# A change to a kernel

A Trainium2 kernel in Tile. Each change is traced through the code before it is run; then its result is given, and at the end why.

## The inputs

From the reference program:

~~~python
D_MODEL = 1024
BATCH = 1
SEQ = 256
DEPTH = 2
MIX_WIDTH = D_MODEL
CONV_WIDTH = MIX_WIDTH // 2
CONV_GROUPS = 4
CONV_WIN = 31
DN_WIDTH = MIX_WIDTH - CONV_WIDTH
DN_HEADS = 4
DN_HEAD_DIM = DN_WIDTH // DN_HEADS
SHORT_CONV = 4
CHUNK = 64
D_FF_DENSE = 2816
N_EXPERTS = 8
TOP_K = 2
D_FF_EXPERT = 3584
N_DENSE = (DEPTH + 1) // 2
N_MOE = DEPTH // 2
DEEPNORM_ALPHA = (2 * DEPTH) ** 0.25
DEEPNORM_BETA = (8 * DEPTH) ** -0.25
LN_EPS = 1e-5
RMS_EPS = 1e-6
L2_EPS = 1e-6
IN_SIZES = (CONV_WIDTH, CONV_WIDTH, DN_WIDTH, DN_WIDTH, DN_WIDTH, DN_WIDTH, DN_HEADS, DN_HEADS)
IN_COLS = sum(IN_SIZES)
IN_SPLITS = tuple(int(s) for s in np.cumsum(IN_SIZES)[:-1])
kernel_name = "hybrid_conformer_deltanet_deepnorm_moe"
_drawn_inputs = setup_inputs
def setup_inputs(seed: int = 0) -> dict:
    key = jax.random.key(seed)
    ks = jax.random.split(key, 24)
    f32 = jnp.float32
    nrm = lambda k, shape, scale: jax.random.normal(k, shape, f32) * scale
    dt = jnp.exp(jax.random.uniform(ks[8], (DEPTH, DN_HEADS), f32, np.log(1e-3), np.log(1e-1)))
    return {
        "x": nrm(ks[0], (BATCH, SEQ, D_MODEL), 1.0),
        "w_in": nrm(ks[1], (DEPTH, D_MODEL, IN_COLS), D_MODEL ** -0.5),
        "conv_dw_w": nrm(ks[2], (DEPTH, CONV_WIN, CONV_WIDTH), CONV_WIN ** -0.5),
        "conv_dw_b": nrm(ks[3], (DEPTH, CONV_WIDTH), 0.02),
        "conv_ln_g": 1.0 + nrm(ks[4], (DEPTH, CONV_WIDTH), 0.02),
        "conv_ln_b": nrm(ks[5], (DEPTH, CONV_WIDTH), 0.02),
        "short_conv_w": nrm(ks[6], (DEPTH, SHORT_CONV, 3 * DN_WIDTH), SHORT_CONV ** -0.5),
        "a_log": jnp.log(jax.random.uniform(ks[7], (DEPTH, DN_HEADS), f32, 1.0, 16.0)),
        "dt_bias": dt + jnp.log(-jnp.expm1(-dt)),
        "out_norm_g": 1.0 + nrm(ks[9], (DEPTH, DN_HEAD_DIM), 0.02),
        "w_out": nrm(ks[10], (DEPTH, MIX_WIDTH, D_MODEL), MIX_WIDTH ** -0.5 * DEEPNORM_BETA),
        "ln_mix_g": 1.0 + nrm(ks[11], (DEPTH, D_MODEL), 0.02),
        "ln_mix_b": nrm(ks[12], (DEPTH, D_MODEL), 0.02),
        "ffn_w_gate": nrm(ks[13], (N_DENSE, D_MODEL, D_FF_DENSE), D_MODEL ** -0.5),
        "ffn_w_up": nrm(ks[14], (N_DENSE, D_MODEL, D_FF_DENSE), D_MODEL ** -0.5),
        "ffn_w_down": nrm(ks[15], (N_DENSE, D_FF_DENSE, D_MODEL), D_FF_DENSE ** -0.5 * DEEPNORM_BETA),
        "router_w": nrm(ks[16], (N_MOE, D_MODEL, N_EXPERTS), D_MODEL ** -0.5),
        "moe_w_gate": nrm(ks[17], (N_MOE, N_EXPERTS, D_MODEL, D_FF_EXPERT), D_MODEL ** -0.5),
        "moe_w_up": nrm(ks[18], (N_MOE, N_EXPERTS, D_MODEL, D_FF_EXPERT), D_MODEL ** -0.5),
        "moe_w_down": nrm(ks[19], (N_MOE, N_EXPERTS, D_FF_EXPERT, D_MODEL), D_FF_EXPERT ** -0.5 * DEEPNORM_BETA),
        "ln_ffn_g": 1.0 + nrm(ks[20], (DEPTH, D_MODEL), 0.02),
        "ln_ffn_b": nrm(ks[21], (DEPTH, D_MODEL), 0.02),
    }
def setup_inputs(seed=0):
    import zlib
    import numpy as np
    out = dict(_drawn_inputs(seed))
    spreads = {}
    factors = {'conv_dw_b': 4.045, 'conv_ln_g': 5.105, 'conv_ln_b': 5.693, 'out_norm_g': 8.0}
    for name, (base, spread) in spreads.items():
        noise = np.random.default_rng([zlib.crc32(name.encode()), seed]).standard_normal(out[name].shape)
        drawn = base * np.exp(spread * noise) if base else spread * noise
        out[name] = __import__('jax').numpy.asarray(drawn.astype(out[name].dtype))
    for name, factor in factors.items():
        out[name] = (out[name] * factor).astype(out[name].dtype)
    return out
~~~

## The kernel

This version passes the check below. Parts that the changes do not touch are left out, as marked.

~~~python
from contextlib import ExitStack
import concourse.bass as bass
import concourse.tile as tile
from concourse import mybir
from concourse._compat import with_exitstack
F32 = mybir.dt.float32
F32R = mybir.dt.float32r
BF16 = mybir.dt.bfloat16
I32 = mybir.dt.int32
U32 = mybir.dt.uint32
AF = mybir.ActivationFunctionType
OP = mybir.AluOpType
PSUM = bass.MemoryType.PSUM
P = 128
T = 256
D = 1024
KD = 8
NH = 4
CT = 4
CW = 31
NE = 8
FF = 2816
FE = 3584
ALPHA = 4.0 ** 0.25
LEVELS = (16, 32, 64)
NPOOL = 12
# ... lines 27 to 33 stand in the diff
C_M16, C_EYE4, C_N = C_B16 + 128, C_B16 + 256, C_B16 + 384
S_DWW, S_DWB, S_LNG, S_LNB, S_SCW, S_ALOG, S_DTB = 0, 124, 128, 132, 136, 184, 188
S_N = 192
@with_exitstack
def tile_hybrid_trunk(ctx: ExitStack, tc: tile.TileContext, A: dict, out: bass.AP, stop=None):
    nc = tc.nc
    pe, act, dve, pool = nc.tensor, nc.scalar, nc.vector, nc.gpsimd
    const = ctx.enter_context(tc.tile_pool(name="const", bufs=1))
    stream = ctx.enter_context(tc.tile_pool(name="stream", bufs=2))
    acts = ctx.enter_context(tc.tile_pool(name="acts", bufs=1))
    tiny = ctx.enter_context(tc.tile_pool(name="tiny", bufs=2))
    xT = stream.tile([P, KD, T], F32, name="xT", tag="raw", bufs=RAW_BUFS)
    nc.sync.dma_start(xT, A["xt"])
    cst = stream.tile([P, C_N], F32, name="cst", tag="raw", bufs=RAW_BUFS)
    nc.scalar.dma_start(cst, A["cst"])
    small = const.tile([P, 2, S_N], F32, name="small")
    nc.scalar.dma_start(small, A["small"])
    wlog = stream.tile([P, 3, KD, 32], F32, name="wlog", tag="raw", bufs=RAW_BUFS)
    nc.scalar.dma_start(wlog, A["wlog"])
    xs = acts.tile([P, 2, D], F32, name="xs")
    nc.scalar.dma_start(xs, A["x"])
    ong = const.tile([P, 2, P], F32, name="ong")
    nc.scalar.dma_start(ong, bass.AP(tensor=A["on_g"].tensor, offset=A["on_g"].offset, ap=[[0, P], [P, 2], [1, P]]))
    keep = const.tile([P, 4, P], F32, name="keep")
    dve.tensor_copy(keep, cst[:, 0:4 * P].rearrange("p (a c) -> p a c", a=4))
    ident, triu, striu, iota = [keep[:, i] for i in range(4)]
    maskb = const.tile([P, len(LEVELS) + 3, P], BF16, name="maskb")
    dve.tensor_copy(maskb, cst[:, C_MASK:].rearrange("p (a c) -> p a c", c=P))
    mask = [maskb[:, i] for i in range(len(LEVELS))]
    b16, m16, eye4 = [maskb[:, len(LEVELS) + i] for i in range(3)]
    ident_a = const.tile([P, P], F32, name="ident_a")
    dve.tensor_scalar(ident_a, ident, ALPHA, None, op0=OP.mult)
    ones = const.tile([P, P], F32, name="ones")
    dve.memset(ones, 1.0)
    onesm = const.tile([P, P], F32, name="onesm")
    dve.memset(onesm, 1.0 / 512.0)
    eps6 = const.tile([P, 1], F32, name="eps6")
    dve.memset(eps6, 1e-6)
    identb = const.tile([P, P], BF16, name="identb")
    dve.tensor_copy(identb, ident)
    negm = const.tile([P, 2, NH, P], BF16, name="negm")
    for i, c in enumerate((C_NEGA, C_NEGL)):
# ... lines 76 to 81 stand in the diff
        h = const.tile(shape, F32R, name=name + "h")
        l = const.tile(shape, F32R, name=name + "l")
# ... lines 84 to 97 stand in the diff
        hi = stream.tile([P, 1024], F32R, name="whi", bufs=HL_BUFS)
        low = stream.tile([P, 1024], F32R, name="wlo", bufs=HL_BUFS)
        src = raw[:, i * 1024:(i + 1) * 1024]
        act.activation(hi, src, AF.Copy)
        eng.tensor_tensor(low, src, hi.bitcast(F32), op=OP.subtract)
        return hi, low
    def halves(ap, eng):
        raw = load_w(ap)
        for i in range(2):
            yield i, *split_half(raw, i, eng)
    def rsqrt(v, n, tag):
        y = tiny.tile([P, n], F32, name="rs_y" + tag)
        t = tiny.tile([P, n], F32, name="rs_t" + tag)
        dve.tensor_scalar(t.bitcast(I32), v.bitcast(I32), 1, None, op0=OP.logical_shift_right)
        dve.tensor_scalar(y.bitcast(I32), t.bitcast(I32), -1.0, float(0x5F3759DF), op0=OP.mult, op1=OP.add)
        for _ in range(3):
            dve.tensor_tensor(t, y, y, op=OP.mult)
            dve.scalar_tensor_tensor(t, t, -0.5, v, op0=OP.mult, op1=OP.mult)
            dve.scalar_tensor_tensor(y, t, 1.5, y, op0=OP.add, op1=OP.mult)
        return y
    def prod3(ps, ah, al, bh, bl, start, stop):
# ... lines 119 to 133 stand in the diff
        mv = tiny.tile([P, 2], F32, name="ln_mv")
        dve.bn_aggr(mv, st)
        v = tiny.tile([P, 1], F32, name="ln_v")
        dve.tensor_scalar(v, mv[:, 1:2], 1e-5, None, op0=OP.add)
        rstd = rsqrt(v, 1, "1")
        for hf in range(2):
            hs = slice(hf * 512, (hf + 1) * 512)
            dve.scalar_tensor_tensor(xs[:, tb, hs], rs[hf], mv[:, 0:1], gb[:, 0, hs], op0=OP.subtract, op1=OP.mult)
            dve.scalar_tensor_tensor(xs[:, tb, hs], xs[:, tb, hs], rstd, gb[:, 1, hs], op0=OP.mult, op1=OP.add)
            if last is not None:
                nc.sync.dma_start(last[:, hs], xs[:, tb, hs])
                continue
            pt = psum.tile([P, 4, P], F32, name="tr")
# ... lines 147 to 152 stand in the diff
        pl = psum.tile([32, T], F32, name="sm")
        for k in range(KD):
            prod3(pl, wh[:, k], wl[:, k], xTh[:, k], xTl[:, k], k == 0, k == KD - 1)
        ls = pl_.tile([32, T], F32, name=name + "_ls")
        dve.tensor_copy(ls, pl)
        pt = psum.tile([P, 2, 32], F32, name="sm")
        for tb in range(2):
            pe.transpose(pt[:, tb], ls[:, tb * P:(tb + 1) * P], ident[:32, :32])
        lg = pl_.tile([P, 2, 32], F32, name=name + "_lg")
        dve.tensor_copy(lg, pt)
        return lg
    def mixer(l):
        with tc.tile_pool(name="mix", bufs=1) as mx, tc.tile_pool(name="mixps", bufs=1, space=PSUM) as psum_:
            class PS:
                @staticmethod
                def tile(shape, dt, name):
# ... lines 169 to 175 stand in the diff
                return m[:, None, :].to_broadcast([P, n, P])
            def inproj(g):
                pp = psum.tile([P, 2, T], F32, name="mm")
                for hf, hi, lo in halves(A["win"][l, g], dve if g in LO_DVE else pool):
                    for m in range(2):
                        for kk in range(4):
                            k, c = 4 * hf + kk, slice(kk * 256 + m * P, kk * 256 + (m + 1) * P)
                            prod3(pp[:, m], hi[:, c], lo[:, c], xTh[:, k], xTl[:, k], k == 0 and m == 0, k == KD - 1)
                return pp
            hp = mx.tile([P, CT, T + CW - 1], F32, name="hp")
            dve.memset(hp[:, :, 0:CW - 1], 0.0)
            def glu(half, g):
                pg = inproj(g)
                sg = mx.tile([P, 2, T], F32, name="sg", tag="scacc", bufs=2)
                act.activation(sg, pg, AF.Tanh, scale=0.5)
                pv = inproj(g + 1)
                dve.scalar_tensor_tensor(hp[:, 2 * half:2 * half + 2, CW - 1:], sg, 1.0, pv, op0=OP.add, op1=OP.mult)
            def shortconv(g, base, dst):
                for half in range(2):
                    acc = mx.tile([P, 2, T], F32, name="scacc", bufs=2)
                    pp = inproj(g + half)
                    for m in range(2):
                        c = 2 * half + m
                        w = sm_[:, S_SCW + 4 * (base + c):S_SCW + 4 * (base + c) + 4]
                        act.activation(acc[:, m], pp[:, m], AF.Copy, scale=w[:, 3:4])
                        for s in (1, 2, 3):
                            dve.scalar_tensor_tensor(acc[:, m, s:], pp[:, m, :T - s], w[:, 3 - s:4 - s], acc[:, m, s:],
                                                     op0=OP.mult, op1=OP.add)
                    act.activation(dst[:, 2 * half:2 * half + 2], acc, AF.Silu)
            def logit_chain():
                lg = rowlogits(mx, psum, wlh[:, l], wll[:, l], "lg")
# ... lines 207 to 210 left out
                act.activation(eb, lg[:, :, 0:NH], AF.Exp, scale=-1.0)
                dve.tensor_tensor(ab, lg[:, :, NH:2 * NH], sm_[:, None, S_DTB:S_DTB + NH].to_broadcast([P, 2, NH]), op=OP.add)
                dve.scalar_tensor_tensor(ax, ab, -1.0, ab, op0=OP.mult, op1=OP.max)
                act.activation(ea, ax, AF.Exp, scale=-1.0)
                uu = mx.tile([P, 2, 2, NH], F32, name="uu")
                dve.tensor_scalar(uu[:, 0], eb, 1.0, None, op0=OP.add)
                dve.tensor_scalar(uu[:, 1], ea, 1.0, None, op0=OP.add)
# ... lines 218 to 220 left out
                dve.reciprocal(ru, uu)
                cr = mx.tile([P, 2, NH], F32, name="cr")
                dve.scalar_tensor_tensor(cr, uu[:, 1], -1.0, ea, op0=OP.add, op1=OP.subtract)
                dve.tensor_tensor(cr, cr, ru[:, 1], op=OP.mult)
                sp = mx.tile([P, 2, NH], F32, name="sp")
                dve.scalar_tensor_tensor(sp, ab, 0.0, lu[:, 1], op0=OP.max, op1=OP.add)
                dve.tensor_tensor(sp, sp, cr, op=OP.subtract)
                gg = mx.tile([P, 2, NH], F32, name="gg")
                dve.tensor_tensor(gg, sp, nega[:, l][:, None, :].to_broadcast([P, 2, NH]), op=OP.mult)
                pgc = psum.tile([P, 2, 2, NH], F32, name="sm")
                pe.matmul(pgc[:, 0], triu, gg, start=True, stop=True)
                pe.matmul(pgc[:, 1], ones, gg, start=True, stop=True)
# ... lines 233 to 235 left out
            kT = mx.tile([P, NH, T], F32, name="kT")
            qT = mx.tile([P, NH, T], F32, name="qT")
            vT = mx.tile([P, NH, T], F32, name="vT")
# ... lines 239 to 244 left out
            junk = mx.tile([P, NH, P], F32, name="junk", tag="dec", bufs=2)
            pks = []
            for tb in range(2):
                ts = slice(tb * P, (tb + 1) * P)
                pk = psum.tile([P, NH, P], F32, name="sm")
                for h in range(NH):
                    pe.matmul(pk[:, h], kT[:, h, ts], kT[:, h, ts], start=True, stop=True)
                    dve.scalar_tensor_tensor(junk[:, h], pk[:, h], 1.0, ident, op0=OP.mult, op1=OP.mult,
                                             accum_out=ssk[:, tb, h:h + 1])
                pks.append(pk)
# ... lines 255 to 258 left out
            dve.tensor_tensor(bA, lrk, gcum, op=OP.subtract)
            bL = mx.tile([P, 2, NH], F32, name="bL")
            dve.tensor_tensor(bL, lrk, gcum, op=OP.add)
            dve.tensor_tensor(bL, bL, lnu, op=OP.subtract)
            def decay(tb, which, col, bias):
                pd = psum.tile([P, NH, P], F32, name="sm")
# ... lines 265 to 276 left out
            Lx = mx.tile([P, NI, P], F32, name="X")
            dve.tensor_tensor(Lx, Lf, bc(m16), op=OP.mult)
            Lp = mx.tile([P, 16, NI], F32, name="Lp")
            dve.tensor_reduce(Lp.rearrange("p j i -> p i j"), Lx.rearrange("p i (b j) -> p i j b", j=16),
                              axis=mybir.AxisListType.X, op=OP.add)
# ... lines 282 to 299 left out
            for tb in range(2):
                pt = psum.tile([P, NH, P], F32, name="sm")
# ... lines 302 to 304 left out
            for lev in range(3):
                last = lev == 2
                Lm = mx.tile([P, NI, P], F32, name="Lm", bufs=2)
                pool.tensor_tensor(Lm, Lf, bc(mask[lev]), op=OP.mult)
                X = mx.tile([P, NI, P], F32, name="X")
                for tb in range(2):
                    hs = range(tb * NH, (tb + 1) * NH)
                    hsl = slice(tb * NH, (tb + 1) * NH)
                    px = psum.tile([P, NH, P], F32, name="sm")
# ... lines 314 to 316 left out
                    pe_ = psum.tile([P, NH, P], F32, name="sm")
# ... lines 318 to 321 left out
                        pd = psum.tile([P, NH, P], F32, name="sm")
# ... lines 323 to 331 left out
            for tb in range(2):
                ts = slice(tb * P, (tb + 1) * P)
                dec = decay(tb, 0, gcum, bA)
                pk = psum.tile([P, NH, P], F32, name="sm")
# ... lines 336 to 338 left out
            peg = psum.tile([P, NH, P], F32, name="sm")
# ... lines 340 to 353 left out
            for tb in range(2):
                pt = psum.tile([P, NH, P], F32, name="sm")
# ... lines 356 to 361 left out
            for tb in range(2):
                pt = psum.tile([P, NH, P], F32, name="sm")
# ... lines 364 to 366 left out
            pt = psum.tile([P, NH, P], F32, name="sm")
# ... lines 368 to 370 left out
            yTh, yTl = [[mx.tile([P, CT, T], F32R, name=n, tag=t, bufs=2 if t == "Lm" else 1) for t in ts]
                        for n, ts in (("yTh", ("Lm", "kT")), ("yTl", ("Lm", "vT")))]
            zg = mx.tile([P, 2, NH, P], F32, name="zg", tag="qT")
            def gate_out(tb, po):
# ... lines 375 to 381 left out
                pt = psum.tile([P, NH, P], F32, name="sm")
# ... lines 383 to 385 left out
                dst = (slice(None), slice(None), slice(tb * P, (tb + 1) * P))
                act.activation(yTh[1][dst], pt, AF.Copy)
                dve.tensor_tensor(yTl[1][dst], pt, yTh[1][dst].bitcast(F32), op=OP.subtract)
            u = mx.tile([P, 2, NH, P], F32, name="u", tag="Dm")
            SX = mx.tile([P, 2, NH, P], F32, name="SX", tag="X")
            S1, X2 = SX[:, 0], SX[:, 1]
            pu = psum.tile([P, NH, P], F32, name="sm")
            for h in range(NH):
                pe.matmul(pu[:, h], Em[:, h], vb[:, 0, h], start=True, stop=True)
            act.activation(u[:, 0], pu, AF.Copy)
            pS = psum.tile([P, NH, P], F32, name="sm")
            for h in range(NH):
                pe.matmul(pS[:, h], kd[:, h], u[:, 0, h], start=True, stop=True)
            act.activation(S1, pS, AF.Copy)
            px = psum.tile([P, NH, P], F32, name="sm")
            for h in range(NH):
                pe.matmul(px[:, h], kT[:, h, P:], S1[:, h], start=True, stop=True)
            for h in range(NH):
                dve.scalar_tensor_tensor(X2[:, h], px[:, h], sB[:, h:h + 1], vb[:, 1, h], op0=OP.mult, op1=OP.add)
            pu = psum.tile([P, NH, P], F32, name="sm")
            for h in range(NH):
                pe.matmul(pu[:, h], Em[:, NH + h], X2[:, h], start=True, stop=True)
            act.activation(u[:, 1], pu, AF.Copy)
            pz = [psum.tile([P, NH, P], F32, name="mm") for _ in range(2)]
            for g in range(2):
                for hf, hi, lo in halves(A["win"][l, 10 + g], pool):
                    for kk in range(2):
                        k, c = 4 * g + 2 * hf + kk, slice(kk * 512, (kk + 1) * 512)
                        for tb in range(2):
                            ts = slice(tb * P, (tb + 1) * P)
                            prod3(pz[tb].rearrange("p h c -> p (h c)"), xTh[:, k, ts], xTl[:, k, ts], hi[:, c], lo[:, c],
                                  k == 0, k == KD - 1)
            for tb in range(2):
                act.activation(zg[:, tb], pz[tb], AF.Silu)
                pool.tensor_tensor(zg[:, tb], zg[:, tb], ong[:, l][:, None, :].to_broadcast([P, NH, P]), op=OP.mult)
            po0 = psum.tile([P, NH, P], F32, name="sm")
# ... lines 422 to 424 left out
            po1 = psum.tile([P, NH, P], F32, name="sm")
# ... lines 426 to 429 left out
            cv = mx.tile([P, CT, T], F32, name="cv")
            cp = mx.tile([P, CT, T], F32, name="cp")
            for half in range(2):
                ca = psum.tile([P, 2, T], F32, name="ca")
                cs = slice(2 * half, 2 * half + 2)
                for j in range(CW - NPOOL, CW):
                    pr = cp[:, cs] if j == CW - NPOOL else mx.tile([P, 2, T], F32, name="pr", bufs=2)
                    for m in range(2):
                        c = 2 * half + m
                        act.activation(pr[:, m], hp[:, c, j:j + T], AF.Copy, scale=dwh[:, l, c * CW + j:c * CW + j + 1])
                    if j > CW - NPOOL:
                        pool.tensor_tensor(cp[:, cs], cp[:, cs], pr, op=OP.add)
                for m in range(2):
                    c = 2 * half + m
                    dve.tensor_scalar(ca[:, m], hp[:, c, 0:T], dwh[:, l, c * CW:c * CW + 1], sm_[:, S_DWB + c:S_DWB + c + 1],
                                      op0=OP.mult, op1=OP.add)
                    for j in range(1, CW - NPOOL):
                        dve.scalar_tensor_tensor(ca[:, m], hp[:, c, j:j + T], dwh[:, l, c * CW + j:c * CW + j + 1], ca[:, m],
                                                 op0=OP.mult, op1=OP.add)
                dve.tensor_tensor(cv[:, cs], ca, cp[:, cs], op=OP.add)
            pm = psum.tile([P, T], F32, name="sm")
            for c in range(CT):
                pe.matmul(pm, onesm, cv[:, c], start=(c == 0), stop=(c == CT - 1))
            dve.tensor_tensor(cv, cv, pm[:, None, :].to_broadcast([P, CT, T]), op=OP.subtract)
            csq = mx.tile([P, CT, T], F32, name="csq", tag="cp")
            act.activation(csq, cv, AF.Square)
            pvv = psum.tile([P, 2], F32, name="sm")
            for tb in range(2):
                for c in range(CT):
                    pe.matmul(pvv[:, tb:tb + 1], csq[:, c, tb * P:(tb + 1) * P], onesm[:, 0:1], start=(c == 0), stop=(c == CT - 1))
            cvar = mx.tile([P, 2], F32, name="cvar")
            dve.tensor_scalar(cvar, pvv, 1e-5, None, op0=OP.add)
            crs = rsqrt(cvar, 2, "2")
            prb = psum.tile([P, T], F32, name="sm")
            for tb in range(2):
                pe.transpose(prb[:, tb * P:(tb + 1) * P], crs[:, tb:tb + 1].to_broadcast([P, P]), ident)
            dve.tensor_tensor(cv, cv, prb[:, None, :].to_broadcast([P, CT, T]), op=OP.mult)
            for c in range(CT):
                act.activation(cv[:, c], cv[:, c], AF.Silu, scale=sm_[:, S_LNG + c:S_LNG + c + 1],
                               bias=sm_[:, S_LNB + c:S_LNB + c + 1])
            act.activation(yTh[0], cv, AF.Copy)
            dve.tensor_tensor(yTl[0], cv, yTh[0].bitcast(F32), op=OP.subtract)
# ... lines 472 to 489 stand in the diff
                @staticmethod
# ... lines 491 to 497 stand in the diff
                residual(tb, py[2 * tb:2 * tb + 2])
            hT = {}
            def gateup(f):
                pp = psum.tile([P, 2, T], F32, name="gu")
                for hf, hi, lo in halves(A["fgu"][f], dve):
                    for m in range(2):
                        for kk in range(4):
                            k, c = 4 * hf + kk, slice(kk * 256 + m * P, kk * 256 + (m + 1) * P)
                            prod3(pp[:, m], hi[:, c], lo[:, c], xTh[:, k], xTl[:, k], k == 0 and m == 0, k == KD - 1)
                sg = fx.tile([P, T], F32, name="sg")
                act.activation(sg, pp[:, 0], AF.Silu)
                dve.tensor_tensor(sg, sg, pp[:, 1], op=OP.mult)
                if f % 2 == 0:
                    hT["h"] = fx.tile([P, 2, T], F32R, name="hTh")
                    hT["l"] = fx.tile([P, 2, T], F32R, name="hTl")
                h, lo_ = hT["h"][:, f % 2], hT["l"][:, f % 2]
# ... lines 514 to 536 stand in the diff
            class PS:
                @staticmethod
# ... lines 539 to 584 stand in the diff
                pm = ex.tile([P, 2, P], F32, name="pm", bufs=2)
                for tb in range(2):
                    if base:
                        dve.tensor_scalar(pm[:, tb], iota, float(base), posm[:, tb, e:e + 1], op0=OP.add, op1=OP.is_equal)
                    else:
                        dve.tensor_scalar(pm[:, tb], iota, posm[:, tb, e:e + 1], None, op0=OP.is_equal)
                return pm
            def combine(e, pm, ysl):
                pt = psum.tile([P, 2, P], F32, name="sm")
                for tb in range(2):
                    pe.transpose(pt[:, tb], pm[:, tb], ident)
                pmT = ex.tile([P, 2, P], F32, name="pmT", bufs=2)
                dve.tensor_copy(pmT, pt)
                for tb in range(2):
                    for n in range(2):
                        pc = psum.tile([P, 512], F32, name="sm")
                        ns = slice(n * 512, (n + 1) * 512)
                        pe.matmul(pc, pmT[:, tb], ysl[:, ns], start=True, stop=True)
                        dve.scalar_tensor_tensor(acc[:, tb, ns], pc, comb[:, tb, e:e + 1], acc[:, tb, ns], op0=OP.mult, op1=OP.add)
            def dispatch(e):
                pm = onehot(e, 0)
                xh = ex.tile([P, KD, P], F32R, name="xeh", bufs=2)
# ... lines 607 to 615 stand in the diff
                return pm, xh, xl
            NJ = FE // 512
            def gateup(e, j, xh, xl):
                pg = psum.tile([P, 512], F32, name="gu")
                pu = psum.tile([P, 512], F32, name="gu")
                for kh in range(2):
                    for w, pp in (("mg", pg), ("mu", pu)):
                        for hf, hi, lo in halves(A[w][e, j, kh], dve):
                            for kk in range(2):
                                k, c = kh * 4 + hf * 2 + kk, slice(kk * 512, (kk + 1) * 512)
                                prod3(pp, xh[:, k], xl[:, k], hi[:, c], lo[:, c], k == 0, k == KD - 1)
                h = ex.tile([P, 512], F32, name="h", bufs=2)
                act.activation(h, pg, AF.Silu)
                dve.tensor_tensor(h, h, pu, op=OP.mult)
                return h
            def down(e, j, h, py):
                pt = psum.tile([P, 4, P], F32, name="sm")
                for k in range(4):
                    pe.transpose(pt[:, k], h[:, k * P:(k + 1) * P], ident)
                hh = ex.tile([P, 4, P], F32R, name="hh", bufs=2)
                hl = ex.tile([P, 4, P], F32R, name="hl", bufs=2)
                act.activation(hh, pt, AF.Copy)
                dve.tensor_tensor(hl, pt, hh.bitcast(F32), op=OP.subtract)
                for kh in range(2):
                    for kk, hi, lo in halves(A["md"][e, j, kh], dve):
                        for n in range(2):
                            c = slice(n * 512, (n + 1) * 512)
# ... lines 643 to 654 stand in the diff
                    ys[e] = [psum.tile([P, 512], F32, name="y") for _ in range(2)]
                down(e, j, h, ys[e])
                if j == NJ - 1:
                    finish(e, disp[e][0], ys[e])
            for e, j in steps:
                h = gateup(e, j, disp[e][1], disp[e][2])
                if j == NJ - 2 and e + 1 < NE:
                    disp[e + 1] = dispatch(e + 1)
                if pend:
# ... lines 664 to 674 stand in the diff
                            for tb in range(2):
                                pe.matmul(pt[:, k], xs[:, tb, (hf * 4 + k) * P:(hf * 4 + k + 1) * P], pm[:, tb], start=(tb == 0), stop=(tb == 1))
                        act.activation(xe[:, hf * 4:hf * 4 + 4], pt, AF.Copy)
                    py = [psum.tile([P, 512], F32, name="y") for _ in range(2)]
                    for j in range(NJ):
                        pg = psum.tile([P, 512], F32, name="gu")
                        pu = psum.tile([P, 512], F32, name="gu")
                        for kh in range(2):
                            for w, pp in (("mg", pg), ("mu", pu)):
                                raw = load_w(A[w][e, j, kh])
                                for kk in range(4):
                                    k = kh * 4 + kk
                                    pe.matmul(pp, xe[:, k], raw[:, kk * 512:(kk + 1) * 512], start=(k == 0), stop=(k == KD - 1))
                        h = ex.tile([P, 512], F32, name="h", bufs=2)
                        act.activation(h, pg, AF.Silu)
                        dve.tensor_tensor(h, h, pu, op=OP.mult)
# ... lines 691 to 697 stand in the diff
                            for kk in range(2):
                                for n in range(2):
                                    c = slice(kk * 1024 + n * 512, kk * 1024 + (n + 1) * 512)
                                    pe.matmul(py[n], hT[:, kh * 2 + kk], raw[:, c], start=(j == 0 and kh == 0 and kk == 0),
                                              stop=(j == NJ - 1 and kh == 1 and kk == 1))
                    finish(e, pm, py)
            for tb in range(2):
                token_ln(tb, [acc[:, tb, n * 512:(n + 1) * 512] for n in range(2)], gb, psum, last=out[tb])
    def dump():
        for tb in range(2):
            nc.sync.dma_start(out[tb], xs[:, tb])
    mixer(0)
    if stop == "mix0":
        return dump()
# ... lines 712 to 718 left out
def layout(inputs):
# ... lines 720 to 723 left out
    A = {}
    A["x"] = c(x.reshape(2, P, D).transpose(1, 0, 2))
    A["xt"] = c(x.T.reshape(KD, P, T).transpose(1, 0, 2))
    wi = g["w_in"]
    wk = wi.reshape(2, KD, P, -1).transpose(0, 2, 1, 3)
# ... lines 729 to 731 left out
    A["win"] = c(np.stack(parts, 1))
    wl = np.zeros((P, 3, KD, 32), np.float32)
    wl[:, 0:2, :, 0:8] = wk[:, :, :, 3072:3080].transpose(1, 0, 2, 3)
    wl[:, 2, :, 0:NE] = g["router_w"][0].reshape(KD, P, NE).transpose(1, 0, 2)
    A["wlog"] = wl
    wo = np.roll(g["w_out"].reshape(2, 4, 2, P, D), 2, axis=1) if DN_FIRST else g["w_out"]
    A["wout"] = c(wo.reshape(2, 4, 2, P, D).transpose(0, 1, 3, 2, 4).reshape(2, 4, P, 2048))
    fg = g["ffn_w_gate"][0].reshape(KD, P, FF // P, P).transpose(2, 1, 0, 3)
    fu = g["ffn_w_up"][0].reshape(KD, P, FF // P, P).transpose(2, 1, 0, 3)
    A["fgu"] = c(np.stack([fg, fu], 3).reshape(FF // P, P, 2048))
    A["fdn"] = c(g["ffn_w_down"][0].reshape(FF // 256, 2, P, D).transpose(0, 2, 1, 3).reshape(FF // 256, P, 2048))
    for n, s in (("mg", "moe_w_gate"), ("mu", "moe_w_up")):
        A[n] = c(g[s][0].reshape(NE, 2, 4, P, FE // 512, 512).transpose(0, 4, 1, 3, 2, 5).reshape(NE, FE // 512, 2, P, 2048))
    A["md"] = c(g["moe_w_down"][0].reshape(NE, FE // 512, 2, 2, P, D).transpose(0, 1, 2, 4, 3, 5).reshape(NE, FE // 512, 2, P, 2048))
    sm = np.zeros((P, 2, S_N), np.float32)
    sm[:, :, S_DWW:S_DWW + CT * CW] = g["conv_dw_w"].reshape(2, CW, CT, P).transpose(3, 0, 2, 1).reshape(P, 2, CT * CW)
    for s, n in ((S_DWB, "conv_dw_b"), (S_LNG, "conv_ln_g"), (S_LNB, "conv_ln_b")):
        sm[:, :, s:s + CT] = g[n].reshape(2, CT, P).transpose(2, 0, 1)
# ... lines 750 to 752 left out
    A["small"] = sm
    A["on_g"] = c(g["out_norm_g"])
    for n in ("ln_mix_g", "ln_mix_b", "ln_ffn_g", "ln_ffn_b"):
        A[n] = c(g[n])
# ... lines 757 to 765 left out
    for i, s in enumerate(LEVELS):
# ... lines 767 to 770 left out
    A["cst"] = cs
    return A
def kernel(**inputs):
# ... lines 774 to 778 left out
    out = nc.dram_tensor("out", (2, P, D), F32, kind="ExternalOutput").ap()
# ... lines 780 to 782 left out
    return r.results[0]["out"].reshape(1, T, D)
~~~

## The check

Each version is built for the chip and then run in the instruction-level simulator with its race detector on. The run must end, and the outputs must be finite and agree with the reference within bounds. A version can fail by a data race, a semaphore race, a deadlock, NaN or inf, wrong values, a read of memory that it has not written, or a refusal by the build. The simulator fills memory that was never written with NaN and refuses most reads of bytes that still belong to an earlier tile. Tile gives a tile its slot at its first write; tiles of one tag take their slots in the order in which the code first writes them, while other ready work may be reordered; a deadlock over slots is found when the kernel is built.

## Change 1, to the kernel above

~~~diff
--- before.py
+++ after.py
@@ -27,7 +27,8 @@
 LO_DVE = (0, 1)
 C_FIRST = True
 DN_FIRST = True
-RAW_BUFS = 6
+RAW_BUFS = 7
+RAW2 = 3
 HL_BUFS = 4
 C_ID, C_TRIU, C_STRIU, C_IOTA, C_NEGA, C_NEGL, C_MASK = 0, 128, 256, 384, 512, 640, 768
 C_B16 = C_MASK + 128 * len(LEVELS)
@@ -76,6 +77,7 @@
         dve.tensor_copy(negm[:, i], cst[:, c:c + P][:, None, :].to_broadcast([P, NH, P]))
     xTh = acts.tile([P, KD, T], F32R, name="xTh")
     xTl = acts.tile([P, KD, T], F32R, name="xTl")
+    hold = {}
     act.activation(xTh, xT, AF.Copy)
     dve.tensor_tensor(xTl, xT, xTh.bitcast(F32), op=OP.subtract)
     def split_small(name, src, shape):
@@ -84,14 +86,21 @@
         dve.tensor_copy(h, src)
         dve.tensor_tensor(l, src, h.bitcast(F32), op=OP.subtract)
         return h, l
-    wlh, wll = split_small("wlog", wlog, [P, 3, KD, 32])
+    wlh, wll = split_small("wlog", wlog[:, 0:2], [P, 2, KD, 32])
+    rwt = const.tile([P, KD, NE], F32, name="rwt")
+    dve.tensor_copy(rwt, wlog[:, 2, :, 0:NE])
     dwh = const.tile([P, 2, CT * CW], F32, name="dwh")
     dve.tensor_scalar(dwh, small[:, :, S_DWW:S_DWW + CT * CW], 0.5, None, op0=OP.mult)
     nega = const.tile([P, 2, NH], F32, name="nega")
     act.activation(nega, small[:, :, S_ALOG:S_ALOG + NH], AF.Exp)
     dve.tensor_scalar(nega, nega, -1.0, None, op0=OP.mult)
     def load_w(ap):
-        raw = stream.tile([P, 2048], F32, name="raw", bufs=RAW_BUFS)
+        n = hold.get("count", 0)
+        hold["count"] = n + 1
+        if "extra" in hold and n % (RAW_BUFS + RAW2) >= RAW_BUFS:
+            raw = hold["extra"].tile([P, 2048], F32, name="raw2", bufs=RAW2)
+        else:
+            raw = stream.tile([P, 2048], F32, name="raw", bufs=RAW_BUFS)
         nc.sync.dma_start(raw, ap)
         return raw
     def split_half(raw, i, eng):
@@ -119,15 +128,18 @@
         pe.matmul(ps, ah, bh, start=start, stop=False, skip_group_check=True)
         pe.matmul(ps, ah, bl, start=False, stop=False, skip_group_check=True)
         pe.matmul(ps, al, bh, start=False, stop=stop, skip_group_check=True)
-    def load_gb(g, b, l):
-        t = acts.tile([P, 2, D], F32, name="lngb")
+    def load_gb(g, b, l, own=None):
+        if own is None:
+            t = stream.tile([P, 2, D], F32, name="lngb", tag="raw", bufs=RAW_BUFS)
+        else:
+            t = own.tile([P, 2, D], F32, name="lngb")
         for i, s in enumerate((g, b)):
-            nc.scalar.dma_start(t[:, i], bass.AP(tensor=s.tensor, offset=s.offset + l * D, ap=[[0, P], [1, D]]))
+            nc.sync.dma_start(t[:, i], bass.AP(tensor=s.tensor, offset=s.offset + l * D, ap=[[0, P], [1, D]]))
         return t
     def residual(tb, rs):
         for n in range(2):
             pe.matmul(rs[n], ident_a, xs[:, tb, n * 512:(n + 1) * 512], start=True, stop=False, skip_group_check=True)
-    def token_ln(tb, rs, gb, psum, last=None):
+    def token_ln(tb, rs, gb, psum, last=None, split=True):
         st = tiny.tile([P, 2, 6], F32, name="ln_st")
         for n in range(2):
             dve.bn_stats(st[:, n], rs[n])
@@ -147,6 +159,12 @@
             for k in range(4):
                 pe.transpose(pt[:, k], xs[:, tb, (hf * 4 + k) * P:(hf * 4 + k + 1) * P], ident)
             dst = (slice(None), slice(hf * 4, hf * 4 + 4), slice(tb * P, tb * P + P))
+            if not split:
+                if hf:
+                    dve.tensor_copy(hold["xTf"][dst], pt)
+                else:
+                    act.activation(hold["xTf"][dst], pt, AF.Copy)
+                continue
             act.activation(xTh[dst], pt, AF.Copy)
             dve.tensor_tensor(xTl[dst], pt, xTh[dst].bitcast(F32), op=OP.subtract)
     def rowlogits(pl_, psum, wh, wl, name):
@@ -169,7 +187,6 @@
                     name = {"tr": "sm"}.get(name, name)
                     return psum_.tile(shape, dt, name=name, bufs={"mm": 2, "sm": 4, "ca": 2}[name])
             psum = PS
-            gb = load_gb(A["ln_mix_g"], A["ln_mix_b"], l)
             sm_ = small[:, l]
             NI = 2 * NH
             def bc(m, n=NI):
@@ -472,18 +489,27 @@
             py = [psum.tile([P, 512], F32, name=n) for n in ("mm", "mm", "ca", "ca")]
             for tb in range(2):
                 residual(tb, py[2 * tb:2 * tb + 2])
+            def oproj(k, hi, lo, tb, n):
+                yk = (1 - k // CT) if DN_FIRST else k // CT
+                ts, c = slice(tb * P, (tb + 1) * P), slice(n * 512, (n + 1) * 512)
+                prod3(py[2 * tb + n], yTh[yk][:, k % CT, ts], yTl[yk][:, k % CT, ts], hi[:, c], lo[:, c], False, k == KD - 1)
+            tail = []
             for g in range(4):
                 for hf, hi, lo in halves(A["wout"][l, g], pool):
-                    k = 2 * g + hf
-                    yk = (1 - k // CT) if DN_FIRST else k // CT
+                    if g >= 2:
+                        tail.append((2 * g + hf, hi, lo))
+                        continue
                     for tb in range(2):
-                        ts = slice(tb * P, (tb + 1) * P)
                         for n in range(2):
-                            c = slice(n * 512, (n + 1) * 512)
-                            prod3(py[2 * tb + n], yTh[yk][:, k % CT, ts], yTl[yk][:, k % CT, ts], hi[:, c], lo[:, c],
-                                  False, k == KD - 1)
-            for tb in range(2):
-                token_ln(tb, py[2 * tb:2 * tb + 2], gb, psum)
+                            oproj(2 * g + hf, hi, lo, tb, n)
+            gb = load_gb(A["ln_mix_g"], A["ln_mix_b"], l)
+            if l:
+                hold["xTf"] = acts.tile([P, KD, T], F32, name="xTf", tag="xTh")
+            for tb in range(2):
+                for n in range(2):
+                    for k, hi, lo in tail:
+                        oproj(k, hi, lo, tb, n)
+                token_ln(tb, py[2 * tb:2 * tb + 2], gb, psum, split=l == 0)
     def ffn(l):
         with tc.tile_pool(name="ffn", bufs=2) as fx, tc.tile_pool(name="ffnps", bufs=1, space=PSUM) as psum_:
             class PS:
@@ -491,7 +517,6 @@
                 def tile(shape, dt, name):
                     return psum_.tile(shape, dt, name=name, bufs={"gu": 3, "y": 4, "tr": 1}[name])
             psum = PS
-            gb = load_gb(A["ln_ffn_g"], A["ln_ffn_b"], l)
             NF = FF // P
             py = [psum.tile([P, 512], F32, name="y") for _ in range(4)]
             for tb in range(2):
@@ -514,23 +539,25 @@
                 act.activation(h, sg, AF.Copy)
                 pool.tensor_tensor(lo_, sg, h.bitcast(F32), op=OP.subtract)
                 return hT["h"], hT["l"]
-            def down(g, h, lo_, last):
-                for kk, hi, lo in halves(A["fdn"][g], dve):
-                    for tb in range(2):
-                        ts = slice(tb * P, (tb + 1) * P)
-                        for n in range(2):
-                            c = slice(n * 512, (n + 1) * 512)
-                            prod3(py[2 * tb + n], h[:, kk, ts], lo_[:, kk, ts], hi[:, c], lo[:, c],
-                                  False, last and kk == 1)
-            pend = None
-            for g in range(NF // 2):
+            def down(kk, hi, lo, h, lo_, tb, n, last):
+                ts, c = slice(tb * P, (tb + 1) * P), slice(n * 512, (n + 1) * 512)
+                prod3(py[2 * tb + n], h[:, kk, ts], lo_[:, kk, ts], hi[:, c], lo[:, c], False, last)
+            NG = NF // 2
+            hs = []
+            for g in range(NG):
                 gateup(2 * g)
-                cur = gateup(2 * g + 1)
-                if pend is not None:
-                    down(g - 1, *pend, False)
-                pend = cur
-            down(NF // 2 - 1, *pend, True)
-            for tb in range(2):
+                hs.append(gateup(2 * g + 1))
+                if 1 <= g < NG - 1:
+                    for kk, hi, lo in halves(A["fdn"][g - 1], dve):
+                        for tb in range(2):
+                            for n in range(2):
+                                down(kk, hi, lo, *hs[g - 1], tb, n, False)
+            tail = [(kk, hi, lo, *hs[g]) for g in (NG - 2, NG - 1) for kk, hi, lo in halves(A["fdn"][g], dve)]
+            gb = load_gb(A["ln_ffn_g"], A["ln_ffn_b"], l)
+            for tb in range(2):
+                for n in range(2):
+                    for i, t in enumerate(tail):
+                        down(*t, tb, n, i == 3)
                 token_ln(tb, py[2 * tb:2 * tb + 2], gb, psum)
     def moe(l):
         with tc.tile_pool(name="moe", bufs=1) as ex, tc.tile_pool(name="moeps", bufs=1, space=PSUM) as psum_:
@@ -539,46 +566,49 @@
                 def tile(shape, dt, name):
                     return psum_.tile(shape, dt, name=name, bufs={"gu": 4, "y": 2, "sm": 2}[name])
             psum = PS
-            gb = load_gb(A["ln_ffn_g"], A["ln_ffn_b"], l)
-            lg = rowlogits(ex, psum, wlh[:, 2], wll[:, 2], "rt")
+            hold["extra"] = ex
+            xTf = hold["xTf"]
+            lg = psum.tile([P, 2, NE], F32, name="sm")
+            pp = psum.tile([P, 3, NE], F32, name="sm")
             mx8 = ex.tile([P, 2, 8], F32, name="mx8")
             ix8 = ex.tile([P, 2, 8], U32, name="ix8")
-            for tb in range(2):
-                dve.max(mx8[:, tb], lg[:, tb, 0:NE])
-                dve.max_index(ix8[:, tb], mx8[:, tb], lg[:, tb, 0:NE])
             ixf = ex.tile([P, 2, 2], F32, name="ixf")
-            dve.tensor_copy(ixf, ix8[:, :, 0:2])
+            sel2 = ex.tile([P, 2, 2, NE], F32, name="sel2")
+            sel = ex.tile([P, 2, NE], F32, name="sel")
+            posm = ex.tile([P, 2, NE], F32, name="posm")
+            for tb in range(2):
+                for k in range(KD):
+                    pe.matmul(lg[:, tb], xTf[:, k, tb * P:(tb + 1) * P], rwt[:, k], start=(k == 0), stop=(k == KD - 1))
+                dve.max(mx8[:, tb], lg[:, tb])
+                dve.max_index(ix8[:, tb], mx8[:, tb], lg[:, tb])
+                dve.tensor_copy(ixf[:, tb], ix8[:, tb, 0:2])
+                for j in range(2):
+                    dve.tensor_tensor(sel2[:, j, tb], iota[:, 0:NE], ixf[:, tb, j:j + 1].to_broadcast([P, NE]), op=OP.is_equal)
+                dve.tensor_tensor(sel[:, tb], sel2[:, 0, tb], sel2[:, 1, tb], op=OP.add)
+                for j in range(tb):
+                    pe.matmul(pp[:, tb], ones, sel[:, j], start=(j == 0), stop=False)
+                pe.matmul(pp[:, tb], striu, sel[:, tb], start=(tb == 0), stop=True)
+                dve.tensor_scalar(posm[:, tb], sel[:, tb], -1e4, 1e4, op0=OP.mult, op1=OP.add)
+                dve.tensor_tensor(posm[:, tb], posm[:, tb], pp[:, tb], op=OP.add)
             dv = ex.tile([P, 2], F32, name="dv")
-            dve.tensor_tensor(dv, mx8[:, :, 1], mx8[:, :, 0], op=OP.subtract)
             gt = ex.tile([P, 2, 2], F32, name="gt")
-            act.activation(gt[:, 1], dv, AF.Exp)
-            dve.tensor_scalar(gt[:, 0], gt[:, 1], 1.0, None, op0=OP.add)
-            dve.reciprocal(gt[:, 0], gt[:, 0])
-            dve.tensor_tensor(gt[:, 1], gt[:, 1], gt[:, 0], op=OP.mult)
-            sel2 = ex.tile([P, 2, 2, NE], F32, name="sel2")
             comb = ex.tile([P, 2, NE], F32, name="comb")
-            sel = ex.tile([P, 2, NE], F32, name="sel")
             cm = ex.tile([P, 2, NE], F32, name="cm")
-            for j in range(2):
-                dve.tensor_tensor(sel2[:, j], iota[:, None, 0:NE].to_broadcast([P, 2, NE]),
-                                  ixf[:, :, j:j + 1].to_broadcast([P, 2, NE]), op=OP.is_equal)
-            dve.tensor_tensor(sel, sel2[:, 0], sel2[:, 1], op=OP.add)
-            dve.tensor_tensor(comb, sel2[:, 0], gt[:, 0][:, :, None].to_broadcast([P, 2, NE]), op=OP.mult)
-            dve.tensor_tensor(cm, sel2[:, 1], gt[:, 1][:, :, None].to_broadcast([P, 2, NE]), op=OP.mult)
-            dve.tensor_tensor(comb, comb, cm, op=OP.add)
-            pp = psum.tile([P, 3, NE], F32, name="sm")
-            pe.matmul(pp[:, 0], striu, sel[:, 0], start=True, stop=True)
-            pe.matmul(pp[:, 1], ones, sel[:, 0], start=True, stop=False)
-            pe.matmul(pp[:, 1], striu, sel[:, 1], start=False, stop=True)
-            pe.matmul(pp[:, 2], ones, sel[:, 0], start=True, stop=False)
-            pe.matmul(pp[:, 2], ones, sel[:, 1], start=False, stop=True)
-            posm = ex.tile([P, 2, NE], F32, name="posm")
-            dve.tensor_scalar(posm, sel, -1e4, 1e4, op0=OP.mult, op1=OP.add)
-            dve.tensor_tensor(posm, posm, pp[:, 0:2], op=OP.add)
             cnt = ex.tile([P, 1], F32, name="cnt")
-            dve.tensor_reduce(cnt, pp[:, 2], axis=mybir.AxisListType.X, op=OP.max)
             cnti = ex.tile([P, 1], I32, name="cnti")
-            dve.tensor_copy(cnti, cnt)
+            def gates():
+                dve.tensor_tensor(dv, mx8[:, :, 1], mx8[:, :, 0], op=OP.subtract)
+                act.activation(gt[:, 1], dv, AF.Exp)
+                dve.tensor_scalar(gt[:, 0], gt[:, 1], 1.0, None, op0=OP.add)
+                dve.reciprocal(gt[:, 0], gt[:, 0])
+                dve.tensor_tensor(gt[:, 1], gt[:, 1], gt[:, 0], op=OP.mult)
+                dve.tensor_tensor(comb, sel2[:, 0], gt[:, 0][:, :, None].to_broadcast([P, 2, NE]), op=OP.mult)
+                dve.tensor_tensor(cm, sel2[:, 1], gt[:, 1][:, :, None].to_broadcast([P, 2, NE]), op=OP.mult)
+                dve.tensor_tensor(comb, comb, cm, op=OP.add)
+                pe.matmul(pp[:, 2], ones, sel[:, 0], start=True, stop=False)
+                pe.matmul(pp[:, 2], ones, sel[:, 1], start=False, stop=True)
+                dve.tensor_reduce(cnt, pp[:, 2], axis=mybir.AxisListType.X, op=OP.max)
+                dve.tensor_copy(cnti, cnt)
             acc = ex.tile([P, 2, D], F32, name="macc")
             dve.tensor_scalar(acc, xs, ALPHA, None, op0=OP.mult)
             def onehot(e, base):
@@ -607,9 +637,10 @@
                 xl = ex.tile([P, KD, P], F32R, name="xel", bufs=2)
                 for hf in range(2):
                     pt = psum.tile([P, 4, P], F32, name="sm")
-                    for k in range(4):
-                        for tb in range(2):
-                            pe.matmul(pt[:, k], xs[:, tb, (hf * 4 + k) * P:(hf * 4 + k + 1) * P], pm[:, tb], start=(tb == 0), stop=(tb == 1))
+                    for tb in range(2):
+                        for k in range(4):
+                            pe.matmul(pt[:, k], xs[:, tb, (hf * 4 + k) * P:(hf * 4 + k + 1) * P], pm[:, tb],
+                                      start=(tb == 0 and k == 0), stop=(tb == 1), skip_group_check=True)
                     s = slice(hf * 4, hf * 4 + 4)
                     act.activation(xh[:, s], pt, AF.Copy)
                     dve.tensor_tensor(xl[:, s], pt, xh[:, s].bitcast(F32), op=OP.subtract)
@@ -643,12 +674,13 @@
                             prod3(py[n], hh[:, kh * 2 + kk], hl[:, kh * 2 + kk], hi[:, c], lo[:, c],
                                   j == 0 and kh == 0 and kk == 0, j == NJ - 1 and kh == 1 and kk == 1)
             def finish(e, pm, py):
-                ysl = ex.tile([P, D], F32, name="ysl", bufs=2)
+                ysl = ex.tile([P, D], F32, name="ysl", bufs=1)
                 for n in range(2):
                     act.activation(ysl[:, n * 512:(n + 1) * 512], py[n], AF.Copy)
                 combine(e, pm, ysl)
             steps = [(e, j) for e in range(NE) for j in range(NJ)]
             disp, ys = {0: dispatch(0)}, {}
+            gates()
             pend = None
             def do_down(e, j, h):
                 if j == 0:
@@ -664,11 +696,13 @@
                     do_down(*pend)
                 pend = (e, j, h)
             do_down(*pend)
+            gb = load_gb(A["ln_ffn_g"], A["ln_ffn_b"], l, ex)
+            del hold["extra"]
             rv = nc.values_load(cnti[0:1, 0:1], min_val=0, max_val=T)
             with tc.If(rv > P):
                 for e in range(NE):
                     pm = onehot(e, P)
-                    xe = ex.tile([P, KD, P], F32, name="xef", bufs=1)
+                    xe = ex.tile([P, KD, P], F32, name="xef", tag="xeh", bufs=2)
                     for hf in range(2):
                         pt = psum.tile([P, 4, P], F32, name="sm")
                         for k in range(4):
@@ -691,7 +725,7 @@
                         pt = psum.tile([P, 4, P], F32, name="sm")
                         for k in range(4):
                             pe.transpose(pt[:, k], h[:, k * P:(k + 1) * P], ident)
-                        hT = ex.tile([P, 4, P], F32, name="hTf", bufs=1)
+                        hT = ex.tile([P, 4, P], F32, name="hTf", tag="hh", bufs=2)
                         act.activation(hT, pt, AF.Copy)
                         for kh in range(2):
                             raw = load_w(A["md"][e, j, kh])
~~~

### Trace

1. Hunks in order.
- `RAW_BUFS` 6 to 7, `RAW2 = 3`.
- `hold` dict.
- `wlh`/`wll` shrink to `[P, 2, KD, 32]`; new `rwt` from `wlog[:, 2, :, 0:NE]`.
- `load_w` takes tag `raw2` in `ex` for 3 of every 10 loads while `hold["extra"]` is set.
- `load_gb` moves to tag `raw` (or `own`) and to `nc.sync`.
- `token_ln(split=False)` writes `hold["xTf"]`, tag `xTh` of `acts`.
- mixer: `gb` load moved; `wout` groups 2 and 3 held in `tail` (tags `whi`, `wlo`).
- ffn: the same, `tail` for `fdn` groups 9 and 10.
- moe: router into PSUM `lg` and `pp` (tag `sm`, bufs 2); `gates()` deferred until after `dispatch(0)`.
- `dispatch`: loop order and start flags; `ysl` bufs 1; `gb` in `ex`; `xe` on tag `xeh`, `hT` on tag `hh`.

2. SBUF, KiB per partition. `raw` +8; `acts` loses `lngb`, −8; `wlh`/`wll` −2; `rwt` +0.25. Mixer and ffn phases shrink by 1.75. In moe: `raw2` +24, `lngb` +8, `ysl` −4, `xef` −4, `hTf` −2, `rt_ls`/`rt_lg` −1.25, net +20.75.
Moe total: stream 56+16+16 = 88; acts `xs`, `xTh`, `xTl` 24; const about 15 (small 1.5, ong 1, keep 2, maskb 1.5, ident_a/ones/onesm 1.5, identb 0.25, negm 2, wlh/wll 4, dwh 1, rest under 0.5); `ex`: raw2 24, lngb 8, macc 8, xeh 8, xel 8, h 4, hh 4, hl 4, ysl 4, pm 2, pmT 2, small tiles about 1, giving 77. The sum is about 204 plus `tiny` (a few hundred bytes per tag), near the roughly 208 KiB usable that the Trainium skill, "SBUF — State Buffer", states.
In bytes: stream 90112; acts 24576; ex large tiles 77824; const 1536+1024+2048+1536+1536+256+2048+4096+992+256+32+4 = 15364; total 207876. The limit is about 212,800, leaving about 4,900 for `tiny` and ten small `ex` tiles, whose contents are under 1 KiB. It fits narrowly; padding is the unknown.

3. Mixer `tail`. Do four held halves exceed `HL_BUFS = 4`? g=2 and g=3 give k=4,5,6,7: four `whi` and four `wlo`. Their slots come from k=0..3, whose `oproj` readers are all written before the tail. Four of four slots, no cycle. `stop` falls on k=7, the last entry for each `py`.

4. `gb` on tag `raw`. `[P, 2, D]` fp32 is 8 KiB, the size of `raw`. It is written after the last `wout` load and lives until `token_ln(1)` ends. The next phase's loads can use the other six slots, and `gb`'s slot frees after `token_ln`, which needs no later load. This closes.

5. `xTf` on tag `xTh`, bufs 1. At l=1 its first write waits for the release of `xTh`. The last readers are `inproj`, `rowlogits` and the `pz` products, all written earlier. After that, moe reads only `xTf` and `xs`; `last=out[tb]` hits `continue` before any transposed copy. `xTf` is written for hf=0,1 and tb=0,1, covering all of `[P, 8, 256]` before the router reads.

6. ffn `tail`. NG = 11. The loop runs `down` for g−1 = 0..8; `tail` holds groups 9 and 10, four halves again. `hs[9]` and `hs[10]` use both `hTh`/`hTl` slots of `fx` (bufs 2). `hs[10]` needs the slot of `hs[8]`, whose `down` is written at g=9, before `gateup(20)`. `hs[9]` takes the slot of `hs[7]`, read at g=8. `i == 3` marks the last product. The slot order holds.

7. Router flags. `lg[:, 0]` starts at k=0; `lg[:, 1]` starts after that group ends and clears bits only, data stay. `pp[:, 0]`: one matmul with start. `pp[:, 1]`: `ones` with start, `striu` with `start=(tb == 0)` false, so it adds. Both match the old values. `rwt[:, k]` and `xTf` are fp32 SBUF operands; `dve.max` reads one PSUM input.

8. `dispatch` flags. `pt` is `[P, 4, P]` fp32, one 2 KiB bank. By the Trainium skill, "PSUM — Partial Sum Buffer", a start clears the written bits of the whole bank on the quadrants written, and later matmuls overwrite where the bit is clear. tb=0,k=0 clears; k=1..3 overwrite and set; tb=1 adds on all four. The sums are right.

9. Tag `sm` in moe has 2 slots; `gu` 4 and `y` 2 fill the other six banks. First writes in code order:
- `lg`: slot A, at tb=0,k=0. Last read: `dve.max_index(ix8[:, 1], ...)`.
- `pp`: slot B. Last read: `dve.tensor_reduce(cnt, pp[:, 2], ...)`, now inside `gates()`.
- `dispatch(0)` `pt` hf=0: needs a slot; A frees after `max_index`.
- `pt` hf=1: B is still held by `pp`. A frees after `act.activation(xh[:, s], pt, ...)` and `dve.tensor_tensor(xl[:, s], pt, ...)` of hf=0.
Does hf=0's release depend on anything later? Its matmuls need `pm` from `onehot(0, 0)`, which needs `posm`, complete before. The copies write `xeh`/`xel`, empty tags. So A frees and hf=1 takes it. Then `gates()` writes `pp[:, 2]` in its existing slot and the reduce frees B. The slot is whichever is free, so `pp` being held only serialises the two halves. No cycle forms.

10. `gates()` data. `pp[:, 2]` restarts the bank after `posm` has read `pp[:, 0:2]`; only bits are cleared. `comb` is written here and first read in `combine`, at e=0, j=6, later in code. `cnti` is written before `values_load`. `dv`, `gt`, `cm` are written before their reads.

11. `load_w` counter. Before moe: 16+16 mixer loads and 33 ffn loads as far as printed, though some `inproj` calls are left out. The offset does not matter: each tile is read only by its two `split_half` calls and then released, so either tag rotates freely. `del hold["extra"]` precedes `tc.If`, so the block uses `raw` only.

12. `ysl` bufs 1. `finish(e)` writes it and `combine` reads it before `finish(e+1)`; the readers need `sm` slots, held only by short-lived tiles. `pm` keeps bufs 2: `dispatch(e+1)` at j=5 takes the slot freed by `combine(e−1)` at step (e, 0).

13. The `If` block. `xe` is 4 KiB like `xeh`, `hT` 2 KiB like `hh`, both with bufs 2. All earlier tiles of those tags have their last readers before the block. `gb` has its own tag in `ex`, is loaded before the block and read after it, so it takes no `raw` slot across the block.

14. Weighing. No fault follows from the printed lines. The riskiest new access is `pp` holding one of two `sm` slots across `dispatch(0)`; it is closed by hf=0's `dve.tensor_tensor(xl[:, s], pt, ...)` freeing the other slot without needing `gates()`. Next is the moe SBUF total, about 5 KB under the limit, then the full use of four `whi`/`wlo` slots. The forecast is a pass, with a refusal for space as the main remaining risk.

Verdict before the run: it passes the check (chance of passing: 77 in 100).

### Result

The version passed the check.

## Why change 1 passed

A near version deadlocked:

~~~text
DeadlockException: Deadlock detected!
Tile raw_14016 (needed by I-13987, BassTileConditionalBlock from kernel.py::699) is waiting for a slot of tag 'raw' (without tag= or offset=, a tile's tag is its name) of pool 'stream' (bufs=7); only 1 of that tag's slots is held (by lngb_13970), but this control-flow block can't start until as many are free as its body uses.
If the tiles on a line above must be live at the same time, raise bufs= for their tag or give some of them another tag.
  line 811, in kernel: with tile.TileContext(nc) as tc:
~~~

From that version to this one:

~~~diff
--- before.py
+++ after.py
@@ -129,6 +129,9 @@
         pe.matmul(ps, ah, bl, start=False, stop=False, skip_group_check=True)
         pe.matmul(ps, al, bh, start=False, stop=stop, skip_group_check=True)
-    def load_gb(g, b, l):
-        t = stream.tile([P, 2, D], F32, name="lngb", tag="raw", bufs=RAW_BUFS)
+    def load_gb(g, b, l, own=None):
+        if own is None:
+            t = stream.tile([P, 2, D], F32, name="lngb", tag="raw", bufs=RAW_BUFS)
+        else:
+            t = own.tile([P, 2, D], F32, name="lngb")
         for i, s in enumerate((g, b)):
             nc.sync.dma_start(t[:, i], bass.AP(tensor=s.tensor, offset=s.offset + l * D, ap=[[0, P], [1, D]]))
@@ -694,5 +697,5 @@
                 pend = (e, j, h)
             do_down(*pend)
-            gb = load_gb(A["ln_ffn_g"], A["ln_ffn_b"], l)
+            gb = load_gb(A["ln_ffn_g"], A["ln_ffn_b"], l, ex)
             del hold["extra"]
             rv = nc.values_load(cnti[0:1, 0:1], min_val=0, max_val=T)
~~~

The most fragile place is `gb` in `moe`. It is loaded before `with tc.If(rv > P):` and read after the block by the final `token_ln`, so its slot stays held across the block.

The deciding rule comes from the message. A control-flow block cannot start until as many slots of a tag are free as its body uses. After `del hold["extra"]`, the body makes 8 × 7 × 6 = 336 `load_w` calls, all on tag `raw`, and so rotates through all 7 slots.

In the near version `load_gb` always took `tag="raw"`. `lngb_13970` held one slot, leaving 6, and `raw_14016` waited for the seventh. That slot frees only after `token_ln`, which comes after the block, so the build found a deadlock.

This version calls `load_gb(A["ln_ffn_g"], A["ln_ffn_b"], l, ex)`, and `t = own.tile([P, 2, D], F32, name="lngb")` gives the tile its own tag in `ex`, at 8 KiB of SBUF. The kernel before the change was safe because `lngb` had its own tag in `acts`. The mixer and ffn still put `gb` on `raw`, but their `token_ln` releases it before the block.

On a chip. No chip run of this version is shown, and a pass in the simulator leaves that open.

The trace in hindsight. Step 13 decided it: `gb` "takes no `raw` slot across the block", though the rule that a block needs its slots free at entry was not stated. Step 14 ranked `pp` riskiest and left this place out.

Step 2 has two false counts. "ten small `ex` tiles": there are twelve, 560 bytes in all. `tiny` "a few hundred bytes per tag": the largest, `ln_st`, is 96 bytes over two slots. The 207876 total recounts correctly.

Step 9's "The slot is whichever is free" gave no source, though slots are indeed taken from a free pool. Steps 5 and 11 rested partly on left-out mixer lines. Step 11's "each tile is read only by its two `split_half` calls" is false inside the `tc.If` block, where `pe.matmul(pp, xe[:, k], raw[:, kk * 512:(kk + 1) * 512], ...)` reads `raw` directly; those tiles are still released after their matmuls. The pass settles the space doubt and the `sm`, `whi` and `wlo` slot orders.

To carry over. When a change moves a tile onto a shared rotating tag, check whether it is written before a `tc.If` block and read after it. If the block does not itself use that tile, its body uses all `bufs` slots of that tag, and the read depends on the block's results, the held slot deadlocks the build.
